# A change to a kernel

A Trainium2 kernel in Tile. Each change is traced through the code before it is run; then its result is given, and at the end why.

## The inputs

From the reference program:

~~~python
D_MODEL = 1024
BATCH = 1
SEQ = 512
DEPTH = 1
GLA_HEADS = 4
GLA_DK = 128
GLA_DV = 256
GLA_GATE_RANK = 16
GLA_GATE_NORM = 16.0
GLA_CHUNK = 64
SWA_HEADS = 16
SWA_KV_HEADS = 4
SWA_HEAD_DIM = 64
SWA_WINDOW = 128
SWA_BLOCK = 128
ROPE_THETA = 500000.0
ROPE_DIM = SWA_HEAD_DIM // 4
PEER_HEADS = 8
PEER_NKEYS = 128
PEER_EXPERTS = PEER_NKEYS * PEER_NKEYS
PEER_QDIM = 256
PEER_TOPK = 16
PEER_TOKEN_BLOCK = 128
NORM_EPS = 1e-6
GLA_KW = GLA_HEADS * GLA_DK
GLA_VW = GLA_HEADS * GLA_DV
SWA_QW = SWA_HEADS * SWA_HEAD_DIM
SWA_KVW = SWA_KV_HEADS * SWA_HEAD_DIM
IN_SPLITS = (GLA_KW, GLA_KW, GLA_VW, GLA_VW, GLA_GATE_RANK, SWA_QW, SWA_KVW, SWA_KVW, D_MODEL, D_MODEL)
IN_WIDTH = sum(IN_SPLITS)
IN_SPLIT_POINTS = tuple(int(v) for v in np.cumsum(IN_SPLITS)[:-1])
kernel_name = 'hybrid_gla_swa_sink_peer'
_drawn_inputs = setup_inputs
def setup_inputs(seed: int = 0) -> dict:
    key = jax.random.key(seed)
    ks = jax.random.split(key, 17)
    f32 = jnp.float32
    nrm = lambda k, shape, scale: jax.random.normal(k, shape, f32) * scale
    return {
        'x': nrm(ks[0], (BATCH, SEQ, D_MODEL), 1.0),
        'norm_mix_g': 1.0 + nrm(ks[1], (DEPTH, D_MODEL), 0.02),
        'w_in': nrm(ks[2], (DEPTH, D_MODEL, IN_WIDTH), D_MODEL ** -0.5),
        'w_gk2': nrm(ks[3], (DEPTH, GLA_GATE_RANK, GLA_KW), GLA_GATE_RANK ** -0.5),
        'b_gk': nrm(ks[4], (DEPTH, GLA_KW), 0.1),
        'gla_norm_g': 1.0 + nrm(ks[5], (DEPTH, GLA_DV), 0.02),
        'q_norm_g': 1.0 + nrm(ks[6], (DEPTH, SWA_HEAD_DIM), 0.02),
        'k_norm_g': 1.0 + nrm(ks[7], (DEPTH, SWA_HEAD_DIM), 0.02),
        'attn_sinks': nrm(ks[8], (DEPTH, SWA_HEADS), 0.1),
        'w_branch_a': nrm(ks[9], (DEPTH, GLA_VW, D_MODEL), GLA_VW ** -0.5),
        'w_branch_b': nrm(ks[10], (DEPTH, SWA_QW, D_MODEL), SWA_QW ** -0.5),
        'w_out': nrm(ks[11], (DEPTH, D_MODEL, D_MODEL), D_MODEL ** -0.5),
        'norm_ffn_g': 1.0 + nrm(ks[12], (DEPTH, D_MODEL), 0.02),
        'w_peer_q': nrm(ks[13], (DEPTH, D_MODEL, PEER_HEADS * PEER_QDIM), D_MODEL ** -0.5),
        'peer_sub_keys': nrm(ks[14], (DEPTH, PEER_HEADS, 2, PEER_NKEYS, PEER_QDIM // 2), (PEER_QDIM // 2) ** -0.5),
        'peer_u': nrm(ks[15], (DEPTH, PEER_EXPERTS, D_MODEL), D_MODEL ** -0.5),
        'peer_v': nrm(ks[16], (DEPTH, PEER_EXPERTS, D_MODEL), D_MODEL ** -0.5),
    }
def setup_inputs(seed=0):
    import zlib
    import numpy as np
    out = dict(_drawn_inputs(seed))
    spreads = {}
    factors = {'norm_mix_g': 3.965,
     'b_gk': 4.169,
     'gla_norm_g': 8.0,
     'q_norm_g': 8.0,
     'k_norm_g': 8.0,
     'attn_sinks': 8.0,
     'norm_ffn_g': 8.0,
     'w_peer_q': 3.943,
     'peer_sub_keys': 3.952,
     'peer_u': 4.374,
     'peer_v': 3.92}
    for name, (base, spread) in spreads.items():
        noise = np.random.default_rng([zlib.crc32(name.encode()), seed]).standard_normal(out[name].shape)
        drawn = base * np.exp(spread * noise) if base else spread * noise
        out[name] = __import__('jax').numpy.asarray(drawn.astype(out[name].dtype))
    for name, factor in factors.items():
        out[name] = (out[name] * factor).astype(out[name].dtype)
    return out
~~~

## The kernel

This version passes the check below. Parts that the changes do not touch are left out, as marked.

~~~python
from contextlib import ExitStack
import numpy as np
import concourse.bass as bass
import concourse.tile as tile
from concourse import mybir
from concourse._compat import with_exitstack
F32 = mybir.dt.float32
F32R = mybir.dt.float32r
BF = mybir.dt.bfloat16
I32 = mybir.dt.int32
U32 = mybir.dt.uint32
AF = mybir.ActivationFunctionType
OP = mybir.AluOpType
AX = mybir.AxisListType
PSUM = bass.MemoryType.PSUM
DRAM = bass.MemoryType.DRAM
D = 1024
T = 512
NT = 4
KB = 8
EPS = 1e-6
NEG = -1e30
SM = dict(gmix=(0, 8), gffn=(8, 16), glag=(16, 18), bgk=(18, 22), qg=(22, 86), kg=(86, 150),
          sink=(150, 166), cos=(166, 198), sin=(198, 230))
NSM = 230
WB = (2, 3)
NGA = 5
NXU = 3
RS = 14
DS = (4, 6, 8, 11, 13, 15, 18, 23)
LO = ((0, 2, 16, 0), (2, 2, 8, 32), (4, 4, 4, 48), (8, 8, 1, 64))
GH = [[f"gk{h}", f"gq{h}", f"gv{h}", f"gv{h}"] for h in range(4)]
UNITS = (["skv"] * 4 + ["glr"] + ["sq"] * 8 + ["gr"] * 8 + ["gb"] * 8
         + GH[0] + GH[1] + ["wb"] * WB[0] + GH[2] + ["wb"] * (WB[1] - WB[0]) + GH[3] + ["wb"] * (8 - WB[1])
         + ["ga"] * NGA + ["wa", "ga"] * (8 - NGA) + ["wa"] * NGA + ["wo"] * 8 + ["wpq"] * 16)
NB = 128
N0 = 33
NOO = 6
AHEAD = 5
LEAD = 17
TAIL = 1
GL = 2
GS = 1
TG = 128
TD = T - TG
NCK = TD // 32
DENSE = [("U", b) for b in range(N0)]
for _b in range(NB):
    DENSE.append(("V", _b))
    if _b + N0 < NB:
        DENSE.append(("U", _b + N0))
@with_exitstack
def tile_block(ctx, tc, xT, wst, smalls, wgk2, keysT, uT, vv, u_rows, v_rows, out):
    nc = tc.nc
    ctx.enter_context(tc.manual_schedule())
    P = ctx.enter_context(tc.tile_pool(name="keep", bufs=1, side="left"))
    PS = ctx.enter_context(tc.tile_pool(name="psum", bufs=1, space=PSUM))
    sF = ctx.enter_context(ExitStack())
    F = sF.enter_context(tc.tile_pool(name="front", bufs=1, side="right"))
    xt = F.tile([128, KB, T], F32, name="xt", tag="gr")
    sm = P.tile([128, NSM], F32, name="sm")
    nc.sync.dma_start(sm, smalls)
    def S(n):
        return sm[:, SM[n][0]:SM[n][1]]
    ones = F.tile([128, 128], F32, name="ones")
    nc.vector.memset(ones, 1.0)
    eps = P.tile([128, 1], F32, name="eps")
    nc.vector.memset(eps, EPS)
    jp = F.tile([128, 128], I32, name="jp")
    nc.gpsimd.iota(jp, pattern=[[1, 128]], base=0, channel_multiplier=-1)
    ident = P.tile([128, 128], F32, name="ident")
    nc.vector.tensor_scalar(ident, jp, 0.0, None, op0=OP.is_equal)
    class Stream:
        def __init__(self, nraw, nsp, ahead):
            self.src, self.raw, self.sp = [], {}, {}
            self.nraw, self.nsp, self.ahead = nraw, nsp, ahead
            self.nd = self.ns = 0
            self.lo_eng = lambda u: nc.gpsimd
            self.defer, self.goal = False, 0
        def dmas(self, n):
            while self.nd < min(n, len(self.src)):
                r = P.tile([128, 1024], F32, name=f"raw{self.nd}", tag="raw", bufs=self.nraw)
                nc.sync.dma_start(r, self.src[self.nd])
                self.raw[self.nd] = r
                self.nd += 1
        def splits(self, n):
            while self.ns < min(n, len(self.src)):
                u = self.ns
                self.dmas(u + 1)
                r = self.raw.pop(u)
                hi = P.tile([128, 1024], F32R, name=f"whi{u}", tag="whi", bufs=self.nsp)
                lo = P.tile([128, 1024], F32R, name=f"wlo{u}", tag="wlo", bufs=self.nsp)
                nc.scalar.copy(hi, r)
                self.lo_eng(u).tensor_tensor(lo, r, hi.bitcast(F32), OP.subtract)
                self.sp[u] = (hi, lo)
                self.ns += 1
        def get(self, u):
            self.dmas(u + self.nraw + 1)
            self.goal = u + 1 + self.ahead
            self.splits(u + 1 if self.defer else self.goal)
            self.dmas(u + self.nraw + 1)
            return self.sp.pop(u)
    st = Stream(3, 3, 2)
# ... lines 104 to 106 left out
        for kind, b in DENSE:
# ... lines 108 to 112 left out
    pos = [0]
    def unit(name):
        assert UNITS[pos[0]] == name, (UNITS[pos[0]], name, pos[0])
        pos[0] += 1
        return st.get(pos[0] - 1)
    mi, nm = [0], [4]
    def mbank(shape=None, dt=F32):
        mi[0] += 1
        return PS.tile(shape or [128, 512], dt, name=f"mm{mi[0]}", tag=f"M{mi[0] % nm[0]}")
    ones_acc = {}
    def split(hi_ap, lo_ap, src, lo_eng=None, hi_eng=None):
        (hi_eng or nc.scalar.copy)(hi_ap, src)
        (lo_eng or nc.gpsimd).tensor_tensor(lo_ap, src, hi_ap.bitcast(F32), OP.subtract)
    def proj(w, act, n=T, c0=0, bank=None, each=None):
        whi, wlo = w
        ahi, alo = act
        ps = bank if bank is not None else mbank()
        whi = whi.rearrange("p (k c) -> p k c", k=KB)
        wlo = wlo.rearrange("p (k c) -> p k c", k=KB)
        for kb in range(KB):
            for i, (a, b) in enumerate(((whi, ahi), (whi, alo), (wlo, ahi))):
                nc.tensor.matmul(ps[:, :n], a[:, kb, :], b[:, kb, c0:c0 + n],
                                 start=(kb == 0 and i == 0), stop=(kb == KB - 1 and i == 2))
            if each is not None:
                each()
        return ps
# ... lines 139 to 151 left out
    def tables(n):
        nc.scalar.preload_act_table_set(n)
    def newton(r, src, sc, m):
        nc.vector.tensor_scalar(m, src, sc, EPS, OP.mult, OP.add)
        nc.vector.tensor_tensor(m, m, r, OP.mult)
        nc.vector.tensor_tensor(m, m, r, OP.mult)
        nc.vector.tensor_scalar(m, m, -0.5, 1.5, OP.mult, OP.add)
        nc.vector.tensor_tensor(r, r, m, OP.mult)
    LNEXP = "natural_log_exp_and_others"
    hhi = P.tile([128, KB, T], F32R, name="hhi", tag="hhi")
    hlo = P.tile([128, KB, T], F32R, name="hlo", tag="hlo")
    sW = ctx.enter_context(ExitStack())
    W = sW.enter_context(tc.tile_pool(name="swa", bufs=1, side="left"))
    Bt = F.tile([128, 4, T], F32, name="Bt", tag="Bt")
    tables(LNEXP)
    st.lo_eng = lambda u: nc.vector if u < 2 else nc.gpsimd
# ... lines 168 to 174 left out
    rb = F.tile([128, T], F32, name="rb", tag="rb")
    rt = F.tile([128, 2, NT], F32, name="rt")
    def x_norm():
        for kb in range(KB):
            s = W.tile([128, T], F32, name="xsq", tag="t2", bufs=6)
# ... lines 180 to 187 left out
        ssq = PS.tile([128, 512], F32, name="ssq", tag="O")
        sst = PS.tile([128, 512], F32, name="sst", tag="PT")
# ... lines 190 to 197 left out
    H = (hhi, hlo)
    mcur = W.tile([128, 128], U32, name="mcur")
    nc.vector.tensor_scalar(mcur, jp, 0.0, None, op0=OP.is_le)
    mprev = W.tile([128, 128], U32, name="mprev")
    nc.vector.tensor_scalar(mprev, jp, 0.0, None, op0=OP.is_gt)
    fcur = W.tile([128, 128], F32, name="fcur")
    nc.vector.tensor_scalar(fcur, jp, 0.0, None, op0=OP.is_ge)
    fprev = W.tile([128, 128], F32, name="fprev")
    nc.vector.tensor_scalar(fprev, jp, 0.0, None, op0=OP.is_lt)
    mbd = F.tile([128, 128], U32, name="mbd")
    nc.vector.tensor_scalar(mbd, jp, 0.0, None, op0=OP.is_ge)
    nc.vector.memset(mbd[0:64, 64:128], 0)
    qg8 = W.tile([128, 64], F32, name="qg8")
    nc.vector.tensor_scalar(qg8, S("qg"), 0.125, None, op0=OP.mult)
    nsink = W.tile([128, 16], F32, name="nsink")
# ... lines 213 to 215 left out
    sq = F.tile([128, NT, 1024], F32, name="sqraw", tag="gb")
    sk = W.tile([128, NT, 256], F32, name="skraw")
    sv = W.tile([128, NT, 256], F32, name="sv")
    qT = F.tile([128, KB, T], F32, name="qT", tag="A16")
    kT = W.tile([128, 2, T], F32, name="kT")
    def heads_norm(raw, nt, t, g):
        nh = 8 // nt
        s = W.tile([128, T], F32, name="hsq", tag="t2", bufs=6)
# ... lines 224 to 226 left out
        ss = W.tile([128, 8], F32, name="hss", tag="hss", bufs=4)
        nc.vector.tensor_reduce(ss, s.rearrange("p (h d) -> p h d", d=64), AX.X, OP.add)
        s1 = W.tile([128, 2, 8], F32, name="hsr", tag="hsr", bufs=4)
# ... lines 230 to 238 left out
        tm = [W.tile([128, nt, nh, 8], F32, name=f"rp{i}", tag="rp", bufs=8) for i in range(4)]
# ... lines 240 to 245 left out
    def transpose_to(dst, srcs, tag):
        p = PS.tile([128, 512], F32, name="tp", tag=tag)
        for i, s in enumerate(srcs):
            nc.tensor.transpose(p[:, i * 128:(i + 1) * 128], s, ident)
        nc.scalar.copy(dst, p[:, :len(srcs) * 128].rearrange("p (a b) -> p a b", b=128))
    def q_prep(c):
        def tr(t):
            transpose_to(qT[:, 4 * c:4 * c + 4, t * 128:(t + 1) * 128],
                         [sq[:, t, (4 * c + i) * 128:(4 * c + i + 1) * 128] for i in range(4)], "PT" if t % 2 else "O")
        for t in range(NT + 2):
            if t < NT:
                heads_norm(sq[:, t:t + 1, c * 512:(c + 1) * 512], 1, t, qg8)
            if t >= 2:
                tr(t - 2)
            yield QP
    QP = 6
    def k_prep():
        def tr(t):
            transpose_to(kT[:, :, t * 128:(t + 1) * 128],
                         [sk[:, t, i * 128:(i + 1) * 128] for i in range(2)], "PT" if t % 2 else "O")
# ... lines 266 to 275 left out
    obh = F.tile([128, KB, T], F32R, name="obh", tag="obh")
    obl = F.tile([128, KB, T], F32R, name="obl", tag="obl")
    def fillers():
        while fill:
            fill.pop(0)()
        st.splits(st.goal)
        st.dmas(st.goal + st.nraw - st.ahead)
    def swa():
        st_ = {}
        def a(i):
            t, kvb, hf = i // 4, (i // 2) % 2, i % 2
            sp = PS.tile([128, 2, 2, 256], F32, name="sp", tag="S2")
# ... lines 288 to 297 left out
            m = W.tile([128, 4, 128], F32, name="sm_", tag="t2", bufs=6)
# ... lines 299 to 307 left out
            stt = W.tile([128, 5, 4], F32, name="stt", tag="stt", bufs=4)
# ... lines 309 to 312 left out
            p = W.tile([128, 4, 128], F32, name="p_", tag="t2", bufs=6)
# ... lines 314 to 320 left out
        def b(i):
            t = i // 4
            p = st_[i]
            pt = PS.tile([128, 4, 128], F32, name="pt", tag="PT")
            for j in range(4):
                nc.tensor.transpose(pt[:, j], p[:, j], ident)
            pc = W.tile([128, 4, 128], F32, name="pc", tag="pc", bufs=2)
            nc.vector.tensor_tensor(pc, pt, fcur[:, None, :].to_broadcast([128, 4, 128]), OP.mult)
            pp = None
            if t:
                pp = W.tile([128, 4, 128], F32, name="pp", tag="pp", bufs=2)
                nc.vector.tensor_tensor(pp, pt, fprev[:, None, :].to_broadcast([128, 4, 128]), OP.mult)
            st_[i] = (pc, pp)
        def c(i):
            t, kvb, hf = i // 4, (i // 2) % 2, i % 2
            pc, pp = st_.pop(i)
            o = PS.tile([128, 2, 128], F32, name="o_", tag="M3" if i % 2 else "O")
# ... lines 338 to 346 left out
        def d(i, o):
            t, kvb, hf = i // 4, (i // 2) % 2, i % 2
            bs = slice(kvb * 4 + hf * 2, kvb * 4 + hf * 2 + 2)
            ts = slice(t * 128, t * 128 + 128)
            split(obh[:, bs, ts], obl[:, bs, ts], o, lo_eng=nc.vector)
# ... lines 352 to 366 left out
    side = []
    def step(n=1):
        for _ in range(n):
            while side:
                try:
                    next(side[0])
                    break
                except StopIteration:
                    side.pop(0)
    def flush():
        while side:
            step()
    wait = [0]
    def tick():
        wait[0] -= 1
        while wait[0] <= 0 and side:
            try:
                wait[0] += next(side[0]) or 4
            except StopIteration:
                side.pop(0)
        wait[0] = max(wait[0], 0)
    side.append(x_norm())
    def evac(dst, src, t, dve=None):
        if t % 2 if dve is None else dve:
            nc.vector.tensor_scalar(dst, src, rt[:, 0, t:t + 1], None, op0=OP.mult)
        else:
            nc.scalar.activation(dst, src, AF.Copy, scale=rt[:, 0, t:t + 1])
# ... lines 394 to 403 left out
    glr = W.tile([16, T], F32, name="glr")
    nc.scalar.copy(glr, ps[0:16, :])
    nc.vector.tensor_tensor(glr, glr, rb[0:16, :], OP.mult)
    wg2 = W.tile([16, T], F32, name="wg2")
    nc.sync.dma_start(wg2, wgk2)
    zm = W.tile([128, T], F32, name="zm")
    nc.gpsimd.memset(zm, 1.0)
    nc.gpsimd.memset(zm.rearrange("p (c s) -> p c s", s=64)[:, :, 0:1], 0.0)
    def decay():
        for h in range(4):
            z = PS.tile([128, T], F32, name="z", tag="PT" if h % 2 else "O")
            nc.tensor.matmul(z, wg2[:, h * 128:(h + 1) * 128], glr, start=True, stop=True)
            az = W.tile([128, T], F32, name="az", tag="t2", bufs=6)
# ... lines 417 to 419 left out
            mz = W.tile([128, T], F32, name="mz", tag="t2", bufs=6)
# ... lines 421 to 433 left out
    gr = F.tile([128, KB, T], F32, name="gr", tag="gr")
    NR = 4
    late, fill = [], []
    def gr_act(d):
        fill.append(lambda: nc.scalar.activation(gb[:, d], gr[:, d], AF.Tanh, scale=0.5))
        late.append(d)
    def gr_late():
        while fill:
            fill.pop(0)()
        while late:
            d = late.pop(0)
            nc.vector.scalar_tensor_tensor(gr[:, d], gb[:, d], 1.0, gr[:, d], OP.add, OP.mult)
    for d in range(8):
        w = unit("gr")
        if d == NR:
            flush()
            gb = F.tile([128, KB, T], F32, name="gb", tag="gb")
# ... lines 451 to 471 left out
    G = sG.enter_context(tc.tile_pool(name="gla", bufs=1, side="right"))
    oT = F.tile([128, 8, T], F32, name="oT", tag="A16")
    am = []
    for i in range(2):
        a_ = G.tile([128, NT, 128], F32, name=f"am{i}")
# ... lines 477 to 479 left out
    def rr_step(n=1):
        for _ in range(n):
            if side:
                g = side.pop(0)
                try:
                    next(g)
                    side.append(g)
                except StopIteration:
                    pass
    def mid():
        n = [0]
        def f():
            n[0] += 1
            if n[0] == 4:
                rr_step(1)
        return f
    def gla_units(h):
        for n in ("gk", "gq"):
            w = unit(f"{n}{h}")
            ps = proj(w, H)
            t_ = G.tile([128, T], F32, name=f"{n}{h}", tag=n, bufs=2)
# ... lines 501 to 504 left out
        v = G.tile([128, NT, 256], F32, name=f"v{h}", tag="v", bufs=2)
# ... lines 506 to 513 left out
    SC = 128 ** -0.5
    def gla(h):
        B = Bt[:, h]
# ... lines 517 to 519 left out
        qt = G.tile([128, T], F32, name="qt", tag="qt", bufs=1)
        kt = G.tile([128, T], F32, name="kt", tag="kt", bufs=1)
        tmp = lambda: G.tile([128, T], F32, name="gt", tag="gt", bufs=3)
# ... lines 523 to 534 left out
        dd = G.tile([128, 8], F32, name="dd", tag="dd", bufs=2)
        nc.scalar.copy(dd, c8(e3)[:, :, 63])
        nc.vector.scalar_tensor_tensor(q, q, SC, e3, OP.mult, OP.mult)
        e4 = tmp()
        nc.scalar.activation(e4, d4, AF.Exp, scale=1.0 / 16)
        nc.gpsimd.tensor_tensor(k, k, e4, OP.mult)
        dt = G.tile([128, NT], F32, name="dt", tag="dt", bufs=2)
# ... lines 542 to 544 left out
        a = PS.tile([128, 2, NT, 128], F32, name="att", tag="S2")
# ... lines 546 to 551 left out
        A = am[h % 2]
# ... lines 553 to 559 left out
        kp = PS.tile([128, 3, 128], F32, name="kp", tag="PT")
        for t in range(3):
            nc.tensor.transpose(kp[:, t], k[:, t * 128:t * 128 + 128], ident)
        ke = G.tile([128, 3, 128], F32, name="ke", tag="ke", bufs=1)
        nc.scalar.copy(ke, kp)
        yield
        s = PS.tile([128, 4, 256], F32, name="st", tag="S2")
# ... lines 567 to 569 left out
        for t in range(3):
            n = G.tile([128, 256], F32, name="state", tag="state", bufs=3)
# ... lines 572 to 577 left out
        for eb in range(2):
            es = slice(eb * 128, eb * 128 + 128)
            o = PS.tile([128, T], F32, name="og", tag="PT" if eb else "O")
# ... lines 581 to 588 left out
        for eb in range(2):
            s_ = G.tile([128, T], F32, name="gsq", tag="gt", bufs=3)
# ... lines 591 to 594 left out
        ss = PS.tile([128, T], F32, name="gss", tag="PT" if h % 2 else "O")
        nc.tensor.matmul(ss, ones, sqs[0], start=True, stop=True)
        tables(LNEXP)
        r = G.tile([128, T], F32, name="grr", tag="gr_", bufs=1)
        nc.scalar.activation(r, ss, AF.Ln, bias=eps, scale=1.0 / 256)
        nc.scalar.activation(r, r, AF.Exp, scale=-0.5)
        newton(r, ss, 1.0 / 256, G.tile([128, T], F32, name="gl", tag="gt", bufs=3))
# ... lines 602 to 605 left out
    def wb_units(ds):
        for d in ds:
            w = unit("wb")
            ps = proj(w, (obh, obl), each=mid())
            nc.vector.scalar_tensor_tensor(gb[:, d], gb[:, d], 1.0, ps, OP.add, OP.mult)
            yield
# ... lines 612 to 630 left out
    gat = F.tile([128, 4, T], F32, name="gat", tag="Bt")
    def ga_unit(d):
        w = unit("ga")
        ps = proj(w, H, each=mid())
        gas[d] = gat[:, d] if d < 4 else gr[:, d - 4]
        nc.vector.tensor_tensor(gas[d], ps, rb, OP.mult)
    def ga_act(d):
        nc.scalar.activation(gas[d], gas[d], AF.Tanh, scale=0.5)
    oah = F.tile([128, KB, T], F32R, name="oah", tag="obh")
    oal = F.tile([128, KB, T], F32R, name="oal", tag="obl")
    def oa_split(d):
        nc.vector.scalar_tensor_tensor(oT[:, d], gr[:, d], 0.5, oT[:, d], OP.mult, OP.mult)
        split(oah[:, d], oal[:, d], oT[:, d], lo_eng=(nc.vector if d % 2 else nc.gpsimd))
# ... lines 644 to 656 left out
    M = sM.enter_context(tc.tile_pool(name="merge", bufs=1, side="right"))
    mh = P.tile([128, KB, T], F32R, name="mh", tag="hhi")
    ml = P.tile([128, KB, T], F32R, name="ml", tag="hlo")
    mrs = {}
    def wa_unit(d):
        w = unit("wa")
        ps = proj(w, (oah, oal))
        r = M.tile([128, T], F32, name="mr", tag="mr", bufs=8)
        nc.vector.scalar_tensor_tensor(r, gas.pop(d), 1.0, ps, OP.add, OP.mult)
        nc.vector.tensor_tensor(r, r, gb[:, d], OP.add)
        mrs[d] = r
# ... lines 668 to 676 left out
    x2 = F.tile([128, KB, T], F32, name="xt2", tag="gr")
    nc.sync.dma_start(x2, xT)
    sM.close()
    bt4 = F.tile([128, 4, T], F32, name="bt4", tag="Bt")
    x1 = F.tile([128, KB, T], F32, name="x1T", tag="A16")
    XP = ctx.enter_context(tc.tile_pool(name="xtok", bufs=1, side="left"))
    DR = ctx.enter_context(tc.tile_pool(name="scratch", bufs=1, space=DRAM))
    ssq = PS.tile([128, 512], F32, name="ssq2", tag="S2")
    xtok = XP.tile([128, D], F32, name="xtok")
    x1s = DR.tile([128, NT, D], F32, name="x1s")
    x1t = F.tile([128, NT, D], F32, name="x1t", tag="gb")
    sR = ctx.enter_context(ExitStack())
    RA = sR.enter_context(tc.tile_pool(name="work", bufs=1, side="left"))
    def slot(dt=F32, name="oo", n=1024):
        return RA.tile([128, n], dt, name=name, tag="oo", bufs=NOO)
# ... lines 692 to 695 left out
    xuh = F.tile([128, KB, T], F32R, name="xuh", tag="obh")
    xul = F.tile([128, KB, T], F32R, name="xul", tag="obl")
    def x1_tail(d):
        if d >= 6:
            nc.tensor.matmul(ssq, ones, sqs.pop(d), start=(d == 6), stop=(d == 7))
        p = PS.tile([128, NT, 128], F32, name="tp", tag="PT" if d % 2 else "O")
        for t in range(NT):
            nc.tensor.transpose(p[:, t], x1[:, d, t * 128:(t + 1) * 128], ident)
        return p
# ... lines 705 to 721 left out
    xh = P.tile([128, KB, T], F32R, name="xh", tag="hhi")
    xl = P.tile([128, KB, T], F32R, name="xl", tag="hlo")
    tables(LNEXP)
    rb = F.tile([128, T], F32, name="rb2", tag="rb")
# ... lines 726 to 730 left out
    xn0 = XP.tile([128, KB, TG], F32, name="xn0", tag="xn0")
    XN, XU = (xh, xl), (xuh, xul)
    qpt = [xtok[:, i * T:(i + 1) * T] for i in range(2)]
    hr, qps = {}, {}
    def xn_hi(kb):
        h = bt4[:, kb % 4]
        nc.vector.scalar_tensor_tensor(h, x1[:, kb], S("gffn")[:, kb:kb + 1], rb, OP.mult, OP.mult)
        nc.scalar.copy(xh[:, kb], h)
        hr[kb] = h
    def xn_lo(kb):
        eng = nc.vector if kb in (1, 3, 6) else nc.gpsimd
        eng.tensor_tensor(xl[:, kb], hr[kb], xh[:, kb].bitcast(F32), OP.subtract)
        nc.scalar.copy(xn0[:, kb], hr.pop(kb)[:, 0:TG])
    def xtok_fill(hf):
        p = PS.tile([128, 512], F32, name="tp", tag="PT" if hf else "O")
        for i in range(4):
            nc.tensor.transpose(p[:, i * 128:(i + 1) * 128], xn0[:, hf * 4 + i], ident)
        nc.scalar.copy(xtok[:, hf * 512:(hf + 1) * 512], p)
    vt, it, w1, w2 = slot(name="vals"), slot(U32, "idx"), slot(name="w1"), slot(name="w2")
    vals, idx = [[x[:, i * 512:(i + 1) * 512].rearrange("p (t h k) -> p t h k", t=NT, h=8) for i in range(2)] for x in (vt, it)]
# ... lines 751 to 753 left out
    posu = w2[:, 0:512].bitcast(U32).rearrange("p (t h k) -> p t h k", t=NT, h=8)
    def top16(jobs):
        for v, ix, src, tmp in jobs:
            nc.vector.max(v[:, 0:8], src)
        for v, ix, src, tmp in jobs:
            nc.vector.max_index(ix[:, 0:8], v[:, 0:8], src)
        for v, ix, src, tmp in jobs:
            nc.vector.match_replace(tmp, v[:, 0:8], src, NEG)
        for v, ix, src, tmp in jobs:
            nc.vector.max(v[:, 8:16], tmp)
        for v, ix, src, tmp in jobs:
            nc.vector.max_index(ix[:, 8:16], v[:, 8:16], tmp)
    def scores(hp):
        qp = qps.pop(hp)
        sc = PS.tile([128, NT, 128], F32, name="sc", tag="PT" if hp % 2 else "O")
        for t in range(NT):
            nc.tensor.matmul(sc[:, t], qp[:, t * 128:(t + 1) * 128], ky[hp // 8][:, hp % 8, :], start=True, stop=True)
        va, ix, hh = vals[hp // 8], idx[hp // 8], hp % 8
# ... lines 772 to 780 left out
    def cands(h):
        top16([(best[:, t, h], posu[:, t, h], cdt[h % 2][:, t], c2t[t]) for t in range(NT)])
    for hp in range(17):
        if hp < 16:
# ... lines 785 to 790 left out
            else:
                nc.scalar.copy(qpt[hp % 2], ps)
            qps[hp] = qpt[hp % 2]
            if hp == 0:
# ... lines 795 to 798 left out
        if hp == NXU - 1:
            sF.close()
            Dn = ctx.enter_context(tc.tile_pool(name="dense", bufs=1, side="right"))
            R = sR.enter_context(tc.tile_pool(name="route", bufs=1, side="left"))
            gate = R.tile([128, NT, 8, 16], F32, name="gate")
            best = gate
            idf = R.tile([128, NT, 16, 16], BF, name="idf")
            idd = R.tile([128, NT, 8, 16], BF, name="idd")
            iof = R.tile([128, 128], F32, name="iof")
            nc.gpsimd.iota(iof, pattern=[[1, 128]], base=0, channel_multiplier=0, allow_small_or_imprecise_dtypes=True)
            qb = Dn.tile([128, 4096], F32, name="qb", tag="gbuf", bufs=2)
            qpt = [qb[:, i * T:(i + 1) * T] for i in range(2)]
        if hp in (5, 6):
            xtok_fill(hp - 5)
        if hp == 7:
            c16 = XP.tile([128, 16, 128], BF, name="c16", tag="xn0")
            clo = XP.tile([128, 16, 128], BF, name="clo")
            for c_, steps in ((c16, ((0, 16, 1, 0),)), (clo, LO)):
                for a0, na, st_, b0 in steps:
                    nc.gpsimd.iota(c_[:, a0:a0 + na], pattern=[[st_, na], [0, 128]], base=b0, channel_multiplier=0,
                                   allow_small_or_imprecise_dtypes=True)
        if hp:
            scores(hp - 1)
        if hp % 2 and hp >= 3:
            cands((hp - 3) // 2)
    cands(7)
    gd = DR.tile([NCK, 128, 4096], F32, name="gd")
    eidx = XP.tile([128, 128], I32, name="eidx")
    wgt = XP.tile([128, 128], F32, name="wgt")
    def tree(dst, m):
        for n in (1, 2, 4):
            nc.vector.tensor_tensor(m[:, 0::2 * n], m[:, 0::2 * n], m[:, n::2 * n], OP.add)
            if n < 4:
                yield
        nc.vector.tensor_tensor(dst, m[:, 0], m[:, 8], OP.add)
    pb = R.tile([128, 2, NT, 128], BF, name="pb")
    pbf = pb.rearrange("p s t x -> p s (t x)")
    def positions():
        pf = posu.rearrange("p t h k -> p (t h k)")
        sl = [slot(dt, "pt_") for dt in (F32, F32, U32)]
        i3, i1, q, q2, m = sl[0][:, 0:512], sl[0][:, 512:], sl[1][:, 0:512], sl[1][:, 512:], sl[2][:, 0:512]
        nc.vector.tensor_scalar(i3, pf, 64.0, 0.75, OP.is_ge, OP.mult)
        nc.vector.tensor_scalar(i1, pf, 32.0, None, OP.is_ge)
        nc.vector.scalar_tensor_tensor(q, pf, 48.0, i3, OP.is_ge, OP.add)
        nc.vector.scalar_tensor_tensor(q2, q, 0.5, i1, OP.mult, OP.add)
        nc.vector.tensor_scalar(m, q2, -8.0, 15.0, OP.mult, OP.add)
        nc.vector.tensor_tensor(m, m, pf, OP.bitwise_and)
        nc.vector.tensor_copy(pbf[:, 1], m)
    def eq_mult(t, sd):
        eq = R.tile([128, 16, 128], BF, name="eq", tag="eq", bufs=1)
        nc.vector.tensor_tensor(eq, pb[:, sd, t, None, :].to_broadcast([128, 16, 128]), c16 if sd else clo,
                                OP.is_equal if sd else OP.is_ge)
        e4 = eq.rearrange("p a (h k) -> p a h k", k=16)
        ix = (idf[:, t, 1:16:2, :] if sd else idd[:, t]).rearrange("p h a -> p a h")
        nc.vector.tensor_tensor(e4, e4, ix[:, :, :, None].to_broadcast([128, 16, 8, 16]), OP.mult)
        return eq
    def decode(t):
        ij = R.tile([128, 2, 128], F32, name="ij", tag="ij", bufs=2)
        for sd in range(2):
            eq = eq_mult(t, sd)
            yield
            yield from tree(ij[:, sd], eq)
        gf = gate[:, t].rearrange("p h k -> p (h k)")
        if t == 0:
            nc.vector.scalar_tensor_tensor(eidx, ij[:, 0], 128.0, ij[:, 1], OP.mult, OP.add)
            nc.vector.tensor_copy(wgt, gf)
            return
        yield
        p = PS.tile([128, 3, 128], F32, name="ijp", tag="PT")
        for i, s_ in enumerate((ij[:, 0], ij[:, 1], gf)):
            nc.tensor.transpose(p[:, i], s_, ident)
        ijg = R.tile([128, 3, 128], F32, name="ijg", tag="ijg", bufs=2)
        nc.scalar.copy(ijg, p)
        ijgs[t] = ijg
    ijgs, hot, gbs = {}, {}, {}
    def onehot(n):
        t, t0 = n // 32 + 1, (n % 32) * 4
        ijg = ijgs[t]
        o = slot(F32, "oh").rearrange("p (s k x) -> p s k x", s=2, k=4)
        for k in range(4):
            c = [ijg[:, r, t0 + k:t0 + k + 1] for r in range(3)]
            nc.vector.tensor_scalar(o[:, 0, k], iof, c[1], None, op0=OP.is_equal)
            nc.vector.tensor_scalar(o[:, 1, k], iof, c[0], c[2], OP.is_equal, OP.mult)
        hot[n] = o
    def gmm(n):
        c, q = n // 8, n % 8
        if q == 0:
            gbs[c] = Dn.tile([128, 128, 32], F32, name="gbuild", tag="gbuf", bufs=2)
        o = hot.pop(n)
        p = PS.tile([128, 4, 128], F32, name="gp", tag=("M2", "M3", "O")[n % 3])
        for k in range(4):
            nc.tensor.matmul(p[:, k], o[:, 0, k], o[:, 1, k], start=True, stop=True)
        nc.scalar.copy(gbs[c].rearrange("p i t -> p t i")[:, q * 4:q * 4 + 4, :], p)
        if q == 7:
            g = gbs.pop(c).rearrange("p i t -> p (i t)")
            for x0, x1_ in ((0, 256), (256, 4096)) if c == NCK - 1 else ((0, 4096),):
                nc.scalar.dma_start(gd[c, :, x0:x1_], g[:, x0:x1_])
    def route():
        b32 = gate.rearrange("p t h k -> p (t h) k")
        for i in range(2):
            nc.scalar.copy(idf[:, :, 8 * i:8 * i + 8], idx[i])
        id0 = idf[:, :, 0:16:2, :]
        nc.scalar.copy(idd[:, :, :, 0], id0[:, :, :, 0])
        nc.vector.tensor_tensor(idd[:, :, :, 1:16], id0[:, :, :, 1:16], id0[:, :, :, 0:15], OP.subtract)
        nc.vector.tensor_copy(pbf[:, 0], posu.rearrange("p t h k -> p (t h k)"))
        positions()
        mx = R.tile([128, 32], F32, name="gmax")
        nc.vector.tensor_copy(mx, b32[:, :, 0])
        nc.vector.tensor_tensor(b32, b32, mx[:, :, None].to_broadcast([128, 32, 16]), OP.subtract)
        nc.scalar.activation(b32, b32, AF.Exp)
        yield
        d1 = decode(1)
        for _ in range(7):
            next(d1)
        ss = R.tile([128, 32], F32, name="gsum")
        nc.vector.tensor_reduce(ss, b32, AX.X, OP.add)
        nc.vector.reciprocal(ss, ss)
        nc.vector.tensor_tensor(b32, b32, ss[:, :, None].to_broadcast([128, 32, 16]), OP.mult)
        yield
        next(d1, None)
        n = 32 * (NT - 1)
        for i in range(AHEAD):
            onehot(i)
        yield
        dec = None
        for i in range(n):
            if i % 32 == DS[0]:
                dec = decode((i // 32 + 2) % NT)
            if dec is not None and i % 32 in DS:
                next(dec, None)
            if i + AHEAD < n:
                onehot(i + AHEAD)
            gmm(i)
            yield
    def gather():
        hd = XP.tile([128, 128], F32, name="hd")
        acc = Lt.tile([128, D], F32, name="acc")
        def issue(rows, g):
            b_ = Dn.tile([128, 4, D], F32, name="rows", tag="gbuf", bufs=2)
            for i in range(4):
                nc.gpsimd.indirect_dma_start(
                    out=b_[:, i], out_offset=None, in_=rows,
                    in_offset=bass.IndirectOffsetOnAxis(ap=eidx[:, 4 * g + i:4 * g + i + 1], axis=0))
            return b_
        todo = [(u_rows, g) for g in range(32)] + [(v_rows, g) for g in range(32)]
        nxt = issue(*todo[0])
        yield
        for n, (rows, g) in enumerate(todo):
# ... lines 947 to 951 left out
            if n == 32:
                nc.scalar.activation(hd, hd, AF.Gelu)
                nc.vector.tensor_tensor(wgt, wgt, hd, OP.mult)
            for i in range(4):
                s_ = 4 * g + i
                if n < 32:
                    nc.vector.scalar_tensor_tensor(cur[:, i], cur[:, i], 1.0, xtok, OP.mult, OP.mult,
                                                   accum_out=hd[:, s_:s_ + 1])
                else:
                    nc.vector.scalar_tensor_tensor(acc, cur[:, i], wgt[:, s_:s_ + 1], acc, OP.mult, OP.add)
                yield
        nc.sync.dma_start(out[0:128, :], acc)
    ring, gts, ws, accs = {}, {}, {}, []
    def get():
        pos[0] += 1
        return st.get(pos[0] - 1)
    def h_step(b, each=None):
        w = get()
        bank = PS.tile([128, 512], F32, name="hp", tag=f"M{b % 2}")
        ps = proj(w, XN, n=TD, c0=TG, bank=bank, each=each)
        g = Dn.tile([128, TD], F32, name="ring", tag="ring", bufs=N0 + 1)
        nc.scalar.activation(g, ps[:, :TD], AF.Gelu)
        ring[b] = g
    def g_load(q):
        g = Lt.tile([128, NCK, 128], F32, name="gt", tag="gt", bufs=2)
        nc.sync.dma_start(g, gd[:, :, q * 128:(q + 1) * 128].rearrange("c j x -> j c x"))
        gts[q] = g
    def w_step(b):
        if b % 4 == 0 and b // 4 + 1 < NB // 4:
            g_load(b // 4 + 1)
        g = gts[b // 4].rearrange("p c (i t) -> p c i t", t=32)[:, :, b % 4, :]
        wr = Lt.tile([128, TD], F32, name="wr", tag="wr", bufs=1)
        nc.vector.tensor_tensor(wr.rearrange("p (c t) -> p c t", t=32),
                                ring.pop(b).rearrange("p (c t) -> p c t", t=32), g, OP.mult)
        hi = Lt.tile([128, TD], F32R, name="wh", tag="wh", bufs=2)
        lo = Lt.tile([128, TD], F32R, name="wl", tag="wl", bufs=2)
        nc.scalar.copy(hi, wr)
        nc.vector.tensor_tensor(lo, wr, hi.bitcast(F32), OP.subtract)
        ws[b] = (hi, lo)
    def v_step(b):
        vh_, vl_ = get()
        hi, lo = ws.pop(b)
        for t in range(TD // 128):
            ts = slice(t * 128, t * 128 + 128)
            for i, (a, v_) in enumerate(((hi, vh_), (lo, vh_), (hi, vl_))):
                for hf in range(2):
                    nc.tensor.matmul(accs[2 * t + hf], a[:, ts], v_[:, hf * 512:(hf + 1) * 512],
                                     start=(b == 0 and i == 0), stop=(b == NB - 1 and i == 2))
    base = len(UNITS)
    st.lo_eng = lambda u: (nc.vector if LEAD - 2 <= u - base <= N0 + 2 else nc.gpsimd if u < base or DENSE[u - base][0] == "U" or (DENSE[u - base][1] > NB - N0 and u % 2) else nc.vector)
    r_ = route()
    per = 32 * (NT - 1) / (N0 - LEAD - TAIL) / KB
    due = [0.0]
    def feed():
        due[0] += per
        while due[0] >= 1:
            due[0] -= 1
            next(r_, None)
    for b in range(N0):
        h_step(b, feed if LEAD <= b < N0 - TAIL else None)
        if b in (RS, RS + 1, LEAD - 1):
            next(r_)
        if b == N0 - TAIL - 1:
# ... lines 1015 to 1017 left out
            Lt = ctx.enter_context(tc.tile_pool(name="late", bufs=1, side="right"))
            side.append(gather())
        if b == N0 - GL:
            g_load(0)
        if b == N0 - GS:
            step()
    big = PS.tile([128, 2, 512], F32, name="oacc", tag="S2")
    accs += [big[:, 0], big[:, 1]] + [PS.tile([128, 512], F32, name="oa_", tag=tg) for tg in ("PT", "O", "M2", "M3")]
    w_step(0)
    gacc = 0.0
    for b in range(NB):
        if b + 1 < NB:
            w_step(b + 1)
        v_step(b)
        if b == NB - 8:
            flush()
            xr = Dn.tile([128, 4, D], F32, name="xr", tag="gbuf", bufs=2)
            nc.sync.dma_start(xr[:, 0:NT - 1], x1s[:, 1:NT])
        if b + N0 < NB:
            h_step(b + N0)
        gacc += 2.4 if b + N0 < NB else 1.0
        while gacc >= 1:
            gacc -= 1
            step()
    flush()
    for t in range(TD // 128):
        for hf in range(2):
            c = slice(hf * 512, (hf + 1) * 512)
            nc.vector.tensor_tensor(xr[:, t, c], xr[:, t, c], accs[2 * t + hf], OP.add)
            nc.sync.dma_start(out[(t + 1) * 128:(t + 2) * 128, c], xr[:, t, c])
def layout(inputs):
    f = np.float32
    A = {k: np.asarray(v) for k, v in inputs.items()}
# ... lines 1051 to 1053 left out
    gq, gk, gv, gr, _, sq, sk, sv, ga, gb = [win[:, o[j]:o[j + 1]] for j in range(10)]
# ... lines 1055 to 1059 left out
    sq = sq[:, cols]
    def ws(w):
        n = w.shape[1] // 128
        return w.reshape(8, 128, n, 128).transpose(2, 1, 0, 3).reshape(n, 128, 1024)
    def tm(w, kk):
        n = w.shape[1]
        return w.reshape(8 // kk, kk, 128, n).transpose(0, 2, 1, 3).reshape(8 // kk, 128, kk * n)
# ... lines 1067 to 1087 left out
    U, V = A["peer_u"][0], A["peer_v"][0]
    C = np.ascontiguousarray
# ... lines 1090 to 1100 left out
def kernel(**inputs):
# ... lines 1102 to 1105 left out
    for name, a in layout(inputs).items():
        arrays[f"in_{name}_dram"] = a
        args.append(nc.dram_tensor(f"in_{name}_dram", a.shape, mybir.dt.from_np(a.dtype), kind="ExternalInput").ap())
    args.append(nc.dram_tensor("out_0_dram", (T, D), F32, kind="ExternalOutput").ap())
# ... lines 1110 to 1114 left out
~~~

## The check

Each version is built for the chip and then run in the instruction-level simulator with its race detector on. The run must end, and the outputs must be finite and agree with the reference within bounds. A version can fail by a data race, a semaphore race, a deadlock, NaN or inf, wrong values, a read of memory that it has not written, or a refusal by the build. The simulator fills memory that was never written with NaN and refuses most reads of bytes that still belong to an earlier tile. Tile gives a tile its slot at its first write; tiles of one tag take their slots in the order in which the code first writes them, while other ready work may be reordered; a deadlock over slots is found when the kernel is built.

## Change 1, to the kernel above

~~~diff
--- before.py
+++ after.py
@@ -26,7 +26,7 @@
 WB = (2, 3)
 NGA = 5
 NXU = 3
-RS = 14
+RS = (4, 6, 7)
 DS = (4, 6, 8, 11, 13, 15, 18, 23)
 LO = ((0, 2, 16, 0), (2, 2, 8, 32), (4, 4, 4, 48), (8, 8, 1, 64))
 GH = [[f"gk{h}", f"gq{h}", f"gv{h}", f"gv{h}"] for h in range(4)]
@@ -34,21 +34,33 @@
          + GH[0] + GH[1] + ["wb"] * WB[0] + GH[2] + ["wb"] * (WB[1] - WB[0]) + GH[3] + ["wb"] * (8 - WB[1])
          + ["ga"] * NGA + ["wa", "ga"] * (8 - NGA) + ["wa"] * NGA + ["wo"] * 8 + ["wpq"] * 16)
 NB = 128
-N0 = 33
+N0 = 48
+NR = 32
 NOO = 6
 AHEAD = 5
-LEAD = 17
-TAIL = 1
+LEAD = 11
+TAIL = 3
 GL = 2
 GS = 1
+WA = 2
 TG = 128
 TD = T - TG
 NCK = TD // 32
-DENSE = [("U", b) for b in range(N0)]
-for _b in range(NB):
-    DENSE.append(("V", _b))
-    if _b + N0 < NB:
-        DENSE.append(("U", _b + N0))
+def dense_order():
+    seq = [("U", b) for b in range(N0)]
+    occ, nu = NR, N0
+    for b in range(NB):
+        if b == 0:
+            occ -= WA
+        if b + WA < NB and not NR <= b + WA < N0:
+            occ -= 1
+        seq.append(("V", b))
+        if nu < NB and occ < NR:
+            seq.append(("U", nu))
+            nu += 1
+            occ += 1
+    return seq
+DENSE = dense_order()
 @with_exitstack
 def tile_block(ctx, tc, xT, wst, smalls, wgk2, keysT, uT, vv, u_rows, v_rows, out):
     nc = tc.nc
@@ -802,8 +814,8 @@
             R = sR.enter_context(tc.tile_pool(name="route", bufs=1, side="left"))
             gate = R.tile([128, NT, 8, 16], F32, name="gate")
             best = gate
-            idf = R.tile([128, NT, 16, 16], BF, name="idf")
-            idd = R.tile([128, NT, 8, 16], BF, name="idd")
+            idf = R.tile([128, NT, 2, 16, 8], BF, name="idf")
+            idd = R.tile([128, NT, 16, 8], BF, name="idd")
             iof = R.tile([128, 128], F32, name="iof")
             nc.gpsimd.iota(iof, pattern=[[1, 128]], base=0, channel_multiplier=0, allow_small_or_imprecise_dtypes=True)
             qb = Dn.tile([128, 4096], F32, name="qb", tag="gbuf", bufs=2)
@@ -822,7 +834,8 @@
         if hp % 2 and hp >= 3:
             cands((hp - 3) // 2)
     cands(7)
-    gd = DR.tile([NCK, 128, 4096], F32, name="gd")
+    gd = DR.tile([NB // 4, 128, NCK, 128], F32, name="gd")
+    hs = DR.tile([N0 - NR, 128, TD], F32, name="hs")
     eidx = XP.tile([128, 128], I32, name="eidx")
     wgt = XP.tile([128, 128], F32, name="wgt")
     def tree(dst, m):
@@ -833,6 +846,8 @@
         nc.vector.tensor_tensor(dst, m[:, 0], m[:, 8], OP.add)
     pb = R.tile([128, 2, NT, 128], BF, name="pb")
     pbf = pb.rearrange("p s t x -> p s (t x)")
+    def kh(v):
+        return v.rearrange("p (t k h) -> p t k h", t=NT, h=8)
     def positions():
         pf = posu.rearrange("p t h k -> p (t h k)")
         sl = [slot(dt, "pt_") for dt in (F32, F32, U32)]
@@ -843,14 +858,14 @@
         nc.vector.scalar_tensor_tensor(q2, q, 0.5, i1, OP.mult, OP.add)
         nc.vector.tensor_scalar(m, q2, -8.0, 15.0, OP.mult, OP.add)
         nc.vector.tensor_tensor(m, m, pf, OP.bitwise_and)
-        nc.vector.tensor_copy(pbf[:, 1], m)
+        nc.vector.tensor_copy(kh(pbf[:, 1]), m.rearrange("p (t h k) -> p t k h", t=NT, h=8))
     def eq_mult(t, sd):
         eq = R.tile([128, 16, 128], BF, name="eq", tag="eq", bufs=1)
         nc.vector.tensor_tensor(eq, pb[:, sd, t, None, :].to_broadcast([128, 16, 128]), c16 if sd else clo,
                                 OP.is_equal if sd else OP.is_ge)
-        e4 = eq.rearrange("p a (h k) -> p a h k", k=16)
-        ix = (idf[:, t, 1:16:2, :] if sd else idd[:, t]).rearrange("p h a -> p a h")
-        nc.vector.tensor_tensor(e4, e4, ix[:, :, :, None].to_broadcast([128, 16, 8, 16]), OP.mult)
+        e4 = eq.rearrange("p a (k h) -> p a k h", h=8)
+        ix = idf[:, t, 1] if sd else idd[:, t]
+        nc.vector.tensor_tensor(e4, e4, ix[:, :, None, :].to_broadcast([128, 16, 16, 8]), OP.mult)
         return eq
     def decode(t):
         ij = R.tile([128, 2, 128], F32, name="ij", tag="ij", bufs=2)
@@ -858,14 +873,16 @@
             eq = eq_mult(t, sd)
             yield
             yield from tree(ij[:, sd], eq)
-        gf = gate[:, t].rearrange("p h k -> p (h k)")
+        gf = gate[:, t].rearrange("p h k -> p k h")
         if t == 0:
             nc.vector.scalar_tensor_tensor(eidx, ij[:, 0], 128.0, ij[:, 1], OP.mult, OP.add)
-            nc.vector.tensor_copy(wgt, gf)
+            nc.vector.tensor_copy(wgt.rearrange("p (k h) -> p k h", h=8), gf)
             return
+        gk = R.tile([128, 128], F32, name="gkh", tag="gkh")
+        nc.vector.tensor_copy(gk.rearrange("p (k h) -> p k h", h=8), gf)
         yield
         p = PS.tile([128, 3, 128], F32, name="ijp", tag="PT")
-        for i, s_ in enumerate((ij[:, 0], ij[:, 1], gf)):
+        for i, s_ in enumerate((ij[:, 0], ij[:, 1], gk)):
             nc.tensor.transpose(p[:, i], s_, ident)
         ijg = R.tile([128, 3, 128], F32, name="ijg", tag="ijg", bufs=2)
         nc.scalar.copy(ijg, p)
@@ -875,10 +892,11 @@
         t, t0 = n // 32 + 1, (n % 32) * 4
         ijg = ijgs[t]
         o = slot(F32, "oh").rearrange("p (s k x) -> p s k x", s=2, k=4)
+        nc.vector.tensor_tensor(o[:, 0], iof[:, None, :].to_broadcast([128, 4, 128]),
+                                ijg[:, 1, t0:t0 + 4][:, :, None].to_broadcast([128, 4, 128]), OP.is_equal)
         for k in range(4):
-            c = [ijg[:, r, t0 + k:t0 + k + 1] for r in range(3)]
-            nc.vector.tensor_scalar(o[:, 0, k], iof, c[1], None, op0=OP.is_equal)
-            nc.vector.tensor_scalar(o[:, 1, k], iof, c[0], c[2], OP.is_equal, OP.mult)
+            nc.vector.tensor_scalar(o[:, 1, k], iof, ijg[:, 0, t0 + k:t0 + k + 1], ijg[:, 2, t0 + k:t0 + k + 1],
+                                    OP.is_equal, OP.mult)
         hot[n] = o
     def gmm(n):
         c, q = n // 8, n % 8
@@ -890,17 +908,18 @@
             nc.tensor.matmul(p[:, k], o[:, 0, k], o[:, 1, k], start=True, stop=True)
         nc.scalar.copy(gbs[c].rearrange("p i t -> p t i")[:, q * 4:q * 4 + 4, :], p)
         if q == 7:
-            g = gbs.pop(c).rearrange("p i t -> p (i t)")
-            for x0, x1_ in ((0, 256), (256, 4096)) if c == NCK - 1 else ((0, 4096),):
-                nc.scalar.dma_start(gd[c, :, x0:x1_], g[:, x0:x1_])
+            g = gbs.pop(c).rearrange("p (q i) t -> p q (i t)", i=4)
+            for x0, x1_ in ((0, 2), (2, 32)) if c == NCK - 1 else ((0, 32),):
+                nc.scalar.dma_start(gd[x0:x1_, :, c].rearrange("q j x -> j q x"), g[:, x0:x1_])
     def route():
         b32 = gate.rearrange("p t h k -> p (t h) k")
         for i in range(2):
-            nc.scalar.copy(idf[:, :, 8 * i:8 * i + 8], idx[i])
-        id0 = idf[:, :, 0:16:2, :]
-        nc.scalar.copy(idd[:, :, :, 0], id0[:, :, :, 0])
-        nc.vector.tensor_tensor(idd[:, :, :, 1:16], id0[:, :, :, 1:16], id0[:, :, :, 0:15], OP.subtract)
-        nc.vector.tensor_copy(pbf[:, 0], posu.rearrange("p t h k -> p (t h k)"))
+            for sd in range(2):
+                nc.scalar.copy(idf[:, :, sd, :, 4 * i:4 * i + 4], idx[i][:, :, sd::2, :].rearrange("p t h a -> p t a h"))
+        nc.scalar.copy(idd[:, :, 0], idf[:, :, 0, 0])
+        nc.vector.tensor_tensor(idd[:, :, 1:16], idf[:, :, 0, 1:16], idf[:, :, 0, 0:15], OP.subtract)
+        yield
+        nc.vector.tensor_copy(kh(pbf[:, 0]), posu.rearrange("p t h k -> p t k h"))
         positions()
         mx = R.tile([128, 32], F32, name="gmax")
         nc.vector.tensor_copy(mx, b32[:, :, 0])
@@ -961,35 +980,52 @@
                     nc.vector.scalar_tensor_tensor(acc, cur[:, i], wgt[:, s_:s_ + 1], acc, OP.mult, OP.add)
                 yield
         nc.sync.dma_start(out[0:128, :], acc)
-    ring, gts, ws, accs = {}, {}, {}, []
-    def get():
+    ring, gts, wrs, ws, accs = {}, {}, {}, {}, []
+    def get(kind, b):
+        assert DENSE[pos[0] - base] == (kind, b)
         pos[0] += 1
         return st.get(pos[0] - 1)
     def h_step(b, each=None):
-        w = get()
+        w = get("U", b)
         bank = PS.tile([128, 512], F32, name="hp", tag=f"M{b % 2}")
         ps = proj(w, XN, n=TD, c0=TG, bank=bank, each=each)
-        g = Dn.tile([128, TD], F32, name="ring", tag="ring", bufs=N0 + 1)
+        if NR <= b < N0:
+            g = Dn.tile([128, TD], F32, name="hw", tag="hw", bufs=2)
+        else:
+            g = Dn.tile([128, TD], F32, name="ring", tag="ring", bufs=NR)
+            ring[b] = g
         nc.scalar.activation(g, ps[:, :TD], AF.Gelu)
-        ring[b] = g
+        if NR <= b < N0:
+            nc.scalar.dma_start(hs[b - NR], g)
+    def h_load(b):
+        if NR <= b < N0:
+            ring[b] = Lt.tile([128, TD], F32, name="hr", tag="hr", bufs=3)
+            nc.sync.dma_start(ring[b], hs[b - NR])
     def g_load(q):
         g = Lt.tile([128, NCK, 128], F32, name="gt", tag="gt", bufs=2)
-        nc.sync.dma_start(g, gd[:, :, q * 128:(q + 1) * 128].rearrange("c j x -> j c x"))
+        nc.sync.dma_start(g, gd[q])
         gts[q] = g
-    def w_step(b):
+    def w_a(b):
+        if b >= NB:
+            return
         if b % 4 == 0 and b // 4 + 1 < NB // 4:
             g_load(b // 4 + 1)
         g = gts[b // 4].rearrange("p c (i t) -> p c i t", t=32)[:, :, b % 4, :]
-        wr = Lt.tile([128, TD], F32, name="wr", tag="wr", bufs=1)
+        wr = Lt.tile([128, TD], F32, name="wr", tag="wr", bufs=2)
         nc.vector.tensor_tensor(wr.rearrange("p (c t) -> p c t", t=32),
                                 ring.pop(b).rearrange("p (c t) -> p c t", t=32), g, OP.mult)
-        hi = Lt.tile([128, TD], F32R, name="wh", tag="wh", bufs=2)
-        lo = Lt.tile([128, TD], F32R, name="wl", tag="wl", bufs=2)
+        hi = Lt.tile([128, TD], F32R, name="wh", tag="wh", bufs=3)
         nc.scalar.copy(hi, wr)
+        wrs[b] = (wr, hi)
+    def w_b(b):
+        if b >= NB:
+            return
+        wr, hi = wrs.pop(b)
+        lo = Lt.tile([128, TD], F32R, name="wl", tag="wl", bufs=3)
         nc.vector.tensor_tensor(lo, wr, hi.bitcast(F32), OP.subtract)
         ws[b] = (hi, lo)
     def v_step(b):
-        vh_, vl_ = get()
+        vh_, vl_ = get("V", b)
         hi, lo = ws.pop(b)
         for t in range(TD // 128):
             ts = slice(t * 128, t * 128 + 128)
@@ -998,7 +1034,7 @@
                     nc.tensor.matmul(accs[2 * t + hf], a[:, ts], v_[:, hf * 512:(hf + 1) * 512],
                                      start=(b == 0 and i == 0), stop=(b == NB - 1 and i == 2))
     base = len(UNITS)
-    st.lo_eng = lambda u: (nc.vector if LEAD - 2 <= u - base <= N0 + 2 else nc.gpsimd if u < base or DENSE[u - base][0] == "U" or (DENSE[u - base][1] > NB - N0 and u % 2) else nc.vector)
+    st.lo_eng = lambda u: (nc.gpsimd if u - base < RS[1] else nc.vector)
     r_ = route()
     per = 32 * (NT - 1) / (N0 - LEAD - TAIL) / KB
     due = [0.0]
@@ -1009,7 +1045,7 @@
             next(r_, None)
     for b in range(N0):
         h_step(b, feed if LEAD <= b < N0 - TAIL else None)
-        if b in (RS, RS + 1, LEAD - 1):
+        if b in RS or b == LEAD - 1:
             next(r_)
         if b == N0 - TAIL - 1:
             for _ in r_:
@@ -1023,22 +1059,32 @@
             step()
     big = PS.tile([128, 2, 512], F32, name="oacc", tag="S2")
     accs += [big[:, 0], big[:, 1]] + [PS.tile([128, 512], F32, name="oa_", tag=tg) for tg in ("PT", "O", "M2", "M3")]
-    w_step(0)
-    gacc = 0.0
-    for b in range(NB):
-        if b + 1 < NB:
-            w_step(b + 1)
+    for b in range(WA):
+        w_a(b)
+        w_b(b)
+    gacc, todo = 0.0, list(DENSE[N0:])
+    def work(g):
+        nonlocal gacc
+        gacc += g
+        while gacc >= 1:
+            gacc -= 1
+            step()
+    for n, (kind, b) in enumerate(todo):
+        if kind == "U":
+            h_step(b)
+            work(1.5)
+            continue
+        paired = n + 1 < len(todo) and todo[n + 1][0] == "U"
+        h_load(b + WA + 2)
+        w_a(b + WA)
+        work(0.7 if paired else 0.4)
+        w_b(b + WA)
         v_step(b)
-        if b == NB - 8:
+        work(0.7 if paired else 0.4)
+        if b == NB - 6:
             flush()
             xr = Dn.tile([128, 4, D], F32, name="xr", tag="gbuf", bufs=2)
             nc.sync.dma_start(xr[:, 0:NT - 1], x1s[:, 1:NT])
-        if b + N0 < NB:
-            h_step(b + N0)
-        gacc += 2.4 if b + N0 < NB else 1.0
-        while gacc >= 1:
-            gacc -= 1
-            step()
     flush()
     for t in range(TD // 128):
         for hf in range(2):
~~~

### Trace

1. Hunks in order.
- Constants: `RS` becomes a tuple. N0 goes 33→48, LEAD to 11, TAIL to 3. A module-level `NR = 32` and `WA = 2` appear, and `dense_order()` builds DENSE.
- `idf`/`idd` are laid out with the head innermost.
- `gd` becomes [32, 128, NCK, 128]. A DRAM tile `hs` of [N0 - NR, 128, TD] is added.
- `kh`, `positions`, `eq_mult` and `decode` move to (k h) order, with a new `gkh` tile.
- `onehot` does one four-wide compare for side 0.
- `gmm` stores in the new `gd` layout.
- `route` fills idf/idd and gains a yield.
- `get` asserts the order. `h_step` splits between tag `hw` (2 slots) and tag `ring` (NR slots). `h_load` uses tag `hr` (3 slots), and `g_load` reads `gd[q]`.
- `w_step` is split into `w_a`/`w_b`, with `wr` 2, `wh` 3 and `wl` 3 slots.
- `lo_eng`, the `RS` test and the main loop are rewritten.

2. Do the route steps still line up with the added yield? The yields are now: after idd, after the Exp, after the gate sum, and after the AHEAD one-hots. The `next(r_)` calls fall at b = 4, 6, 7 and 10, so there are four. `feed` starts at b = 11. It runs for b = 11..44, which is 34 × 8 calls at `per` = 96/34/8, giving about 96 steps, and `for _ in r_` at b = 44 takes any remainder. The counts agree.

3. Layouts. `idx[i]` is [p, t, 8, 16]. `[:, :, sd::2, :]` keeps 4 heads, and the transposed [p, t, 16, 4] matches `idf[:, :, sd, :, 4*i:4*i+4]`. Row hp = 8i + hh means head 4i + hh//2 and side hh%2, so the heads fall in the right columns. `pbf[:, 0]` and `pbf[:, 1]` are both written through (t k h), and `e4` is split as (k h) against `ix[:, :, None, :]` of [128, 16, 1, 8]. `gf`, `wgt` and `gkh` use (k h) as well, so the slot order is the same for index and weight. This is a consistent permutation.

4. `onehot`: `o[:, 0]` is [128, 4, 128]. `iof` is broadcast over k and `ijg[:, 1, t0:t0+4]` over x. Both inputs start at partition 0 in SBUF, so the different-quadrant hazard that the Trainium skill describes for two SBUF inputs does not arise. The values equal the former four compares.

5. `gd`: `g` is viewed as [j, q, (i t)] with i = 4, and the store goes to `gd[x0:x1_, :, c]` as j q x. `gd[q]` is [128 j, NCK, 128], which is what `gt` holds. The last chunk stores q 0..1 and then 2..31. Agreement is complete.

6. Which `NR` do `hs`, `h_step` and `h_load` see? `dense_order` is a module function and sees 32. Inside `tile_block`, the printed and untouched lines read `gr = F.tile(...)` and then `NR = 4`, used in `if d == NR:`. That assignment makes `NR` local to `tile_block`, and the nested functions close over it. `h_step`, `h_load` and the `hs` shape therefore use 4, unless an unseen line reassigns it. No printed line does.

7. First effect of NR = 4: `hs` is [44, 128, 384]. For b = 0..3 the Gelu goes to `ring`, with `bufs=NR` = 4 slots. For b = 4..47 it goes to `hw` and is stored at `hs[b - 4]`, rows 0..43. This is in bounds, and SBUF use falls: the ring goes from 34 × 1536 B to 4 × 1536 B.

8. Is `ring[4]` present when needed? `h_load(b + WA + 2)` at V0 is `h_load(4)`. `w_a(4)` runs at V2, so the reload starts in time. `w_a(0)` and `w_a(1)` before the loop read ring[0] and ring[1]. No missing key results, and `hr` with 3 slots holds b+2..b+4 in turn.

9. The order from DENSE, with its own NR = 32: occ starts at 32. At b = 0 it loses 2, then 1 because 2 is below 32, leaving 29. V0 is followed by U48 and occ is 30. At b = 1 it is 29, then U49. The same holds at b = 2, 3 and 4, giving U50, U51 and U52. The lists match the `get` assertions, so nothing stops there.

10. Slots of tag `ring` by hand. Tiles 0, 1, 2 and 3 fill the four slots.
- U48 needs tile 0's slot, freed by the `w_a(0)` multiply.
- U49 takes tile 1's, freed by `w_a(1)`.
- U50 takes tile 2's, whose read `w_a(2)` was issued at V0.
- U51 takes tile 3's, whose read `w_a(3)` was issued at V1.
- The slots now hold 48, 49, 50 and 51. U52, right after V4, needs the slot of tile 48.

11. When is ring[48] read? Only by `w_a(48)`, at V46, since WA = 2. U52's `nc.scalar.activation(g, ps[:, :TD], AF.Gelu)` therefore waits for a VectorE multiply 42 V steps later. Under `tc.manual_schedule()`, the next ScalarE work, such as `nc.scalar.copy(hi, wr)` in `w_a(7)`, stands behind that Gelu. `w_b(7)` needs that `hi`, and later VectorE work stands behind `w_b(7)`. The multiply for 48 is never reached, so the wait closes on itself.

12. Could reordering around the blocked Gelu break the cycle? U52 holds bank M0, because `tag=f"M{b % 2}"`, so U54's matmuls cannot write their bank. U54's split weights then keep slots of `whi`/`wlo`, which have three each and are first written in stream order. The weights of later V steps cannot all be loaded. The copy to `hi` in `w_a(48)` needs a `wh` slot (3 slots), released only by V45's matmuls, and the multiply ahead of it needs a `wr` slot (2 slots), freed only after `w_b(46)`, whose `wl` slot (3 slots) waits for V43's matmuls. V43 and V45 lie beyond the stalled stream. The cycle survives reordering.

13. Remaining places. `work` declares `nonlocal gacc`, bound in `tile_block`, which is legal. The reload `hr` reads `hs` rows whose store was issued in the first U phase. `xr` is placed at V122 after `flush()`, and the gather's 256 or so steps come before that. None of these gives a failure ahead of the fault in step 11. The bodies of `gather` and `scores` are partly left out and are not needed.

14. Weighing: the layout changes trace through, and the loop was evidently sized for a 32-slot ring. The local `NR = 4` shrinks the ring to four slots while DENSE still issues U blocks as though 32 existed. The fifth refill waits on a read that comes after it on every schedule. Nothing found earlier gives another failure. The forecast is a slot deadlock, expected when the kernel is built.

Verdict before the run: it deadlocks (chance of passing: 4 in 100).

### Result

The version deadlocked.

~~~text
DeadlockException: Deadlock detected!
Tile rows_8975 (needed by I-8978, InstDMACopy from kernel.py::958) is waiting for a slot of tag 'gbuf' of pool 'dense' (bufs=2); all of that tag's slots are held by rows_8752, rows_8893.
Tile ring_8891 (needed by I-8892, InstActivation from kernel.py::997) is waiting for a slot of tag 'ring' (without tag= or offset=, a tile's tag is its name) of pool 'dense' (bufs=4); all of that tag's slots are held by ring_8592, ring_8660, ring_8743, ring_8824.
Tile raw156_9000 (needed by I-9001, InstDMACopy from kernel.py::95) is waiting for a slot of tag 'raw' of pool 'keep' (bufs=3); all of that tag's slots are held by raw153_8860, raw154_8917, raw155_8941.
If the tiles on a line above must be live at the same time, raise bufs= for their tag or give some of them another tag.
  line 1156, in kernel: with tile.TileContext(nc) as tc:
~~~

## Trying a fix

Steps 6, 10 and 11 found it: the local `NR = 4` gives `bufs=4`, and `ring_8891`, wanted by the Gelu `I-8892`, waits behind the four named holders. Left-out lines may use that local, so the new constant needs its own name everywhere.

~~~diff
--- before.py
+++ after.py
@@ -36,5 +36,5 @@
 NB = 128
 N0 = 48
-NR = 32
+NRING = 32
 NOO = 6
 AHEAD = 5
@@ -49,12 +49,12 @@
 def dense_order():
     seq = [("U", b) for b in range(N0)]
-    occ, nu = NR, N0
+    occ, nu = NRING, N0
     for b in range(NB):
         if b == 0:
             occ -= WA
-        if b + WA < NB and not NR <= b + WA < N0:
+        if b + WA < NB and not NRING <= b + WA < N0:
             occ -= 1
         seq.append(("V", b))
-        if nu < NB and occ < NR:
+        if nu < NB and occ < NRING:
             seq.append(("U", nu))
             nu += 1
@@ -836,5 +836,5 @@
     cands(7)
     gd = DR.tile([NB // 4, 128, NCK, 128], F32, name="gd")
-    hs = DR.tile([N0 - NR, 128, TD], F32, name="hs")
+    hs = DR.tile([N0 - NRING, 128, TD], F32, name="hs")
     eidx = XP.tile([128, 128], I32, name="eidx")
     wgt = XP.tile([128, 128], F32, name="wgt")
@@ -990,16 +990,16 @@
         bank = PS.tile([128, 512], F32, name="hp", tag=f"M{b % 2}")
         ps = proj(w, XN, n=TD, c0=TG, bank=bank, each=each)
-        if NR <= b < N0:
+        if NRING <= b < N0:
             g = Dn.tile([128, TD], F32, name="hw", tag="hw", bufs=2)
         else:
-            g = Dn.tile([128, TD], F32, name="ring", tag="ring", bufs=NR)
+            g = Dn.tile([128, TD], F32, name="ring", tag="ring", bufs=NRING)
             ring[b] = g
         nc.scalar.activation(g, ps[:, :TD], AF.Gelu)
-        if NR <= b < N0:
-            nc.scalar.dma_start(hs[b - NR], g)
+        if NRING <= b < N0:
+            nc.scalar.dma_start(hs[b - NRING], g)
     def h_load(b):
-        if NR <= b < N0:
+        if NRING <= b < N0:
             ring[b] = Lt.tile([128, TD], F32, name="hr", tag="hr", bufs=3)
-            nc.sync.dma_start(ring[b], hs[b - NR])
+            nc.sync.dma_start(ring[b], hs[b - NRING])
     def g_load(q):
         g = Lt.tile([128, NCK, 128], F32, name="gt", tag="gt", bufs=2)
~~~

With 32 slots, U48 to U79 follow the reads of tiles 0 to 31, and U80 comes after `w_a(48)` at V46. `ring` and `hw` together take 34 slots, as before the change. The risk is space: the late tiles `wr`, `wh`, `wl` and `hr` add six slots of 1536 bytes and `gkh` adds 512 bytes, while the left-out lines hide when the route pools close. Nothing printed shows a second fault, so a pass is likely. Chance of passing: 86 in 100.

The patched version gave wrong values.

~~~text
output 0 (1, 512, 1024): relative error 3.346e-02 (under 2e-2 is asked for); farthest at (0, 255, 774): -31.260616302490234 for -8.914056777954102
~~~

### A second try, on top of the first

The first deadlock is gone. The run now ends, and a second fault that it hid shows: relative error 3.346e-02 against 2e-2, farthest at token 255, in the block `t = 1`. `route` runs `next(d1)` seven times before `gate` is divided by its sum. `decode(1)` yields three times per side, and its seventh yield is the bare one before the transposes. The change put `nc.vector.tensor_copy(gk.rearrange(...), gf)` ahead of that yield, so `gk` takes the bare Exp values. Before the change the transposes read the view `gf` after it, once `b32` had been multiplied by the reciprocal. Tokens 128 to 255 thus get gates without the division; blocks 2, 3 and 0 decode later and are right. The repair has to copy after the yield and keep the yield count.

~~~diff
--- before.py
+++ after.py
@@ -879,7 +879,7 @@
             nc.vector.tensor_copy(wgt.rearrange("p (k h) -> p k h", h=8), gf)
             return
+        yield
         gk = R.tile([128, 128], F32, name="gkh", tag="gkh")
         nc.vector.tensor_copy(gk.rearrange("p (k h) -> p k h", h=8), gf)
-        yield
         p = PS.tile([128, 3, 128], F32, name="ijp", tag="PT")
         for i, s_ in enumerate((ij[:, 0], ij[:, 1], gk)):
~~~

The eighth `next(d1, None)` now copies `gk` after the multiply that normalises `b32`, and the transposes follow it in the same step. Yields keep their number, so the `DS` steps and the other blocks keep their place. The single `gkh` slot frees after each block's transposes, so no deadlock is expected. Building and running already succeeded; the remaining risk is another small numeric fault beneath the error of block 1. Chance of passing: 94 in 100.

The patched version passed the check.

The pass confirms both repairs together: the first run showed the deadlock gone, the second that moving the `gkh` copy brought the values within bounds. The patch cures both faults for the check and gives up no part of the change; it was not run on a chip. The first forecast's "Nothing printed shows a second fault" was false: `decode` and `route` were printed.

## Why change 1 failed

`NR = 4` inside `tile_block` makes that name local, so the nested functions read 4 while the module function `dense_order()` reads 32. A tile waits for a slot of its tag, and here the release comes after the waiter: tile 48 is read by `w_a(48)`, called at V46, and U52's Gelu stands ahead of it. The rule comes from the message and the code. The kernel before the change also held `NR = 4`, but its ring used `bufs=N0 + 1`.

The deadlock hid a second fault. A generator's code runs up to the `yield` at which its caller stops, so a copy placed before that `yield` takes the values of that moment. A view read after it gives the later ones. Where a read and a write touch the same bytes, Tile keeps them in the order in which the code issues them, and it does not know which value was meant. Before the change the view `gf` protected block 1.

On a chip. The build stops while the instructions are being ordered, so no program exists and nothing reaches a chip.

The trace in hindsight. The forecast of a deadlock was right. Step 6 decided it, with steps 10 and 11; bufs=4 in the message settles the doubt about an unseen reassignment of `NR`.

Step 14, "the layout changes trace through": false. The first try's run, with the deadlock gone, gave wrong values, and the patched version passed once the copy into `gk` stood below the `yield`. Step 2 counted `route`'s yields but not those of `decode`, and step 3 compared the order of the elements without asking when `gkh` is filled.

Step 12, "released only by V45's matmuls", is incomplete rather than wrong: `w_b(45)` also reads that `hi`, but V45's matmuls need its `lo` and so come after it. The conclusion stands.

To carry over. When a change adds a module constant that both module functions and nested functions use, search the enclosing function for an assignment of the same name. Then recount each pool's slots with the value each scope really sees. When a change replaces a view by a copy in a generator, count the yields and find what the caller writes between the copy and the old read.
